# A change to a kernel

A Trainium2 kernel in Tile. Each change is traced through the code before it is run; then its result is given, and at the end why.

## The inputs

From the reference program:

~~~python
D_MODEL = 1024
BATCH = 1
SEQ = 1024
DEPTH = 2
GRID_W = 64
CTX_LEN = 256
N_MOD = 6
EPS = 1e-6
MLA_HEADS = 8
MLA_NOPE = 64
MLA_ROPE = 32
MLA_V = 64
MLA_Q_LORA = 256
MLA_KV_LORA = 128
ROPE_BASE = 10000.0
Q_BLOCK = 128
CONV_CH = 256
CONV_K = 31
HY_CH = 256
HY_ORDER = 2
HY_SHORT_K = 3
HY_EMB = 33
HY_BANDS = 16
HY_HID = 64
HY_DECAY_SLOW = 3.07
HY_DECAY_FAST = 15.35
MLA_OUT = MLA_HEADS * MLA_V
MIX_WIDTH = MLA_OUT + CONV_CH + HY_CH
OFF_KV = MLA_Q_LORA
OFF_CONV = OFF_KV + MLA_KV_LORA + MLA_ROPE
OFF_HY = OFF_CONV + 2 * CONV_CH
IN_COLS = OFF_HY + (HY_ORDER + 1) * HY_CH
N_EXPERTS = 16
EXPERT_FF = 1024
CAPACITY_FACTOR = 2
kernel_name = 'hybrid_mla_conformer_hyena_ec_block'
~~~

The reference program's inputs, by name, type and shape:

~~~text
x: float32 [1, 1024, 1024]
c: float32 [1, 1024]
ctx: float32 [1, 256, 1024]
c_ctx: float32 [1024]
mod_w: float32 [2, 1024, 6144]
mod_b: float32 [2, 6144]
norm1_g: float32 [2, 1024]
w_in: float32 [2, 1024, 1696]
q_a_g: float32 [2, 256]
w_q_b: float32 [2, 256, 768]
kv_a_g: float32 [2, 128]
w_kv_b: float32 [2, 128, 1024]
conv_dw_w: float32 [2, 31, 256]
conv_dw_b: float32 [2, 256]
conv_ln_g: float32 [2, 256]
conv_ln_b: float32 [2, 256]
hy_short_w: float32 [2, 3, 768]
hy_short_b: float32 [2, 768]
hy_w1: float32 [2, 33, 64]
hy_b1: float32 [2, 64]
hy_w2: float32 [2, 64, 64]
hy_b2: float32 [2, 64]
hy_w3: float32 [2, 64, 1024]
hy_sin_freq: float32 [2, 2, 64]
hy_decay: float32 [2, 256]
hy_skip: float32 [2, 2, 256]
group_norm_g: float32 [2, 1024]
w_out: float32 [2, 1024, 1024]
norm2_g: float32 [2, 1024]
router_w: float32 [2, 1024, 16]
w_gate: float32 [2, 16, 1024, 1024]
w_up: float32 [2, 16, 1024, 1024]
w_down: float32 [2, 16, 1024, 1024]
final_norm_g: float32 [1024]
~~~

## The kernel

This version passes the check below. Parts that the changes do not touch are left out, as marked.

~~~python
import math
from contextlib import ExitStack
import numpy as np
import concourse.bass as bass
import concourse.tile as tile
from concourse import bacc as _bacc
from concourse import mybir
from concourse.bass_utils import run_bass_kernel_spmd as _run
from concourse.masks import make_identity
F32 = mybir.dt.float32
F32R = mybir.dt.float32r
U32 = mybir.dt.uint32
AF = mybir.ActivationFunctionType
ALU = mybir.AluOpType
AX = mybir.AxisListType
EPS = 1e-6
ATT_SCALE = 96.0 ** -0.5
NPT = 16
HY0, HYN = 0, 5
PADW = 15 + 1024 + 15 + 256 + 15
def _bc(ap, n):
    return bass.AP(tensor=ap.tensor, offset=ap.offset, ap=[[0, n]] + [list(x) for x in ap.ap])
class Kernel:
    def __init__(self, nc, tc, A, out, es, dbg=None):
        self.nc, self.tc, self.A, self.out, self.dbg = nc, tc, A, out, dbg or {}
        self.T, self.S, self.V, self.G = nc.tensor, nc.scalar, nc.vector, nc.gpsimd
        self.pp = None
        self.dp = es.enter_context(tc.tile_pool(name="dram", bufs=1, space=bass.MemoryType.DRAM))
        self.cp = es.enter_context(tc.tile_pool(name="const", bufs=1))
        self.n = 0
    def pool(self, es, name, bufs=2):
        return es.enter_context(self.tc.tile_pool(name=name, bufs=bufs, reuse_waits="tile"))
    def banks(self, es, **tags):
        assert sum(tags.values()) <= 8
        self.n += 1
        pool = es.enter_context(self.tc.tile_pool(name=f"psum{self.n}", bufs=1, space=bass.MemoryType.PSUM, reuse_waits="tile"))
        def ps(tag, shape=(128, 512)):
            self.n += 1
            return pool.tile(list(shape), F32, name=f"{tag}{self.n}", tag=tag, bufs=tags[tag])
        return ps
    def t(self, pool, shape, dt, tag, bufs=None):
        self.n += 1
        return pool.tile(list(shape), dt, name=f"{tag}_{self.n}", tag=tag, bufs=bufs)
    def dump(self, name, ap):
        if name in self.dbg:
            self.nc.sync.dma_start(self.dbg[name], ap)
    def hilo(self, hi, lo, src, eng=None):
        self.S.activation(hi, src, AF.Copy)
        (eng or self.V).tensor_tensor(lo, src, hi.bitcast(F32), ALU.subtract)
    def mm3(self, out, ah, al, bh, bl, first, last):
        mm = self.T.matmul
        mm(out, ah, bh, start=first, stop=False, skip_group_check=True)
        mm(out, ah, bl, start=False, stop=False, skip_group_check=True)
        mm(out, al, bh, start=False, stop=last, skip_group_check=True)
    def mm(self, out, a, b, first=True, last=True):
        self.T.matmul(out, a, b, start=first, stop=last, skip_group_check=True)
    def rsqrt(self, out, ss):
        n = out.shape[-1]
        self.G.tensor_scalar(out, ss, EPS, None, ALU.add)
        self.G.tensor_tensor(out, out, self.mhalf[: out.shape[0], :n], ALU.pow)
# ... lines 61 to 79 left out
        self.gd = [self.t(d, [8, 2, 128, 3, 256], F32, f"gd{l}") for l in range(2)]
# ... lines 81 to 86 left out
        nc, A, V = self.nc, self.A, self.V
# ... lines 88 to 114 left out
    def sin(self, P, out, x, n):
        V = self.V
        k = self.t(P, [64, n], F32, "sk")
        MAGIC = 12582912.0
# ... lines 119 to 128 left out
    def filter_taps(self, l, F, P, ps):
        nc, A, S, V, G = self.nc, self.A, self.S, self.V, self.G
# ... lines 131 to 151 left out
        wk = (w1, w2)
        chunks = [(c, min(512, npos - c)) for c in range(0, npos, 512)]
        for k in range(2):
            K = 33 if k == 0 else 64
# ... lines 156 to 192 left out
    def spectra(self, F, P, ps, jobs, lo_t, nk, units, mats, er_, n, nrm_i):
        nc, A, S, V, G = self.nc, self.A, self.S, self.V, self.G
        J = []
# ... lines 196 to 214 left out
        for nm, s_, op in (("pe", "p", ALU.add), ("po", "p", ALU.subtract), ("qo", "q", ALU.subtract), ("qe", "q", ALU.add)):
# ... lines 216 to 231 left out
            for un, ex, m, kind, unit in units:
                if un != nm:
                    continue
                W = self.t(P, [128, 2, nk, 128], F32R, "fw", bufs=2)
# ... lines 236 to 251 left out
    def filters(self):
        A = self.A
        with ExitStack() as es:
            M = self.pool(es, "mod", 2)
            F = self.pool(es, "taps", 1)
# ... lines 257 to 261 left out
            with ExitStack() as es2:
                P = self.pool(es2, "mlp", 1)
# ... lines 264 to 271 left out
            P = self.pool(es, "spectra", 2)
# ... lines 273 to 284 left out
    def win(self, l, M):
        nc, A, S, V, G = self.nc, self.A, self.S, self.V, self.G
        last = l == 1
        with ExitStack() as es:
            H = self.pool(es, f"hT{l}", 1)
# ... lines 290 to 294 left out
            with ExitStack() as es2:
                P = self.pool(es2, f"qkv{l}", 2)
# ... lines 297 to 307 left out
                for g0, g1 in ((0, 4), (4, 8), (8, 10)):
                    ctx = g0 == 8
                    N = 128 * (g1 - g0)
                    xs = []
                    for i in range(g0, g1):
                        x = self.t(P, [128, 1024], F32, "xin", bufs=4)
                        if l == 0:
                            src = A["x"][128 * i:128 * i + 128] if not ctx else A["ctx"][128 * (i - 8):128 * (i - 8) + 128]
                        else:
                            src = self.xd[0][128 * i:128 * i + 128]
                        nc.sync.dma_start(x, src)
                        junk = self.t(P, [128, 1024], F32, "junk", bufs=1)
                        st = self.t(P, [128, 1], F32, "st", bufs=4)
# ... lines 321 to 323 left out
                        V.tensor_scalar(x, x, r, None, ALU.mult)
                        xs.append(x)
                    a, b = (2, 3) if ctx else (0, 1)
                    for k in range(8):
                        p = ps("t")
                        for i, x in enumerate(xs):
                            self.T.transpose(p[:, 128 * i:128 * i + 128], x.rearrange("p (f k) -> p k f", k=8)[:, k, :], self.ident)
                        sl = slice(128 * g0, 128 * g0 + N)
# ... lines 332 to 334 left out
                        V.tensor_tensor(hl[:, k, sl], v[:, :N], hh[:, k, sl].bitcast(F32), ALU.subtract)
                    noq = ctx and last
                    c0 = 256 if noq else 0
                    tq = [None if noq and f < 2 else ps("q") for f in range(4)]
                    for i in range(g0, g1):
                        p = ps("mm")
                        for k in range(8):
                            self.mm3(p[:, c0:448], hh[:, k, 128 * i:128 * i + 128], hl[:, k, 128 * i:128 * i + 128],
                                     wh[:, k, c0:448], wl[:, k, c0:448], k == 0, k == 7)
                        st = self.t(P, [128, 2], F32, "st2", bufs=4)
                        r = self.t(P, [128, 2], F32, "rst2", bufs=4)
# ... lines 346 to 351 left out
                        if not noq:
                            S.activation(u[:, 0:256], p[:, 0:256], AF.Copy, scale=r[:, 0:1])
                        S.activation(u[:, 256:384], p[:, 256:384], AF.Copy, scale=r[:, 1:2])
                        if ctx:
                            V.tensor_copy(u[:, 384:416], p[:, 384:416])
# ... lines 357 to 361 left out
                        for f in range(4):
                            if tq[f] is None:
                                continue
                            w = 128 if f < 3 else 32
                            self.T.transpose(tq[f][0:w, 128 * j:128 * j + 128], u[:, 128 * f:128 * f + w], self.ident)
                    for f in range(3):
                        if tq[f] is None:
                            continue
                        dh, dl = (M["qh"][:, f, sl], M["ql"][:, f, sl]) if f < 2 else (M["kvh"][:, sl], M["kvl"][:, sl])
                        S.activation(dh, tq[f][:, :N], AF.Copy, scale=gq[:, f:f + 1])
                        V.scalar_tensor_tensor(dl, tq[f][:, :N], gq[:, f:f + 1], dh.bitcast(F32), ALU.mult, ALU.subtract)
                    S.activation(M["kr"][64:96, sl], tq[3][0:32, :N], AF.Copy)
                    V.tensor_tensor(M["kr"][96:128, sl], tq[3][0:32, :N], M["kr"][64:96, sl].bitcast(F32), ALU.subtract)
            with ExitStack() as es2:
                P = self.pool(es2, f"wfm{l}", 2)
                ps = self.banks(es2, mm=8)
                nc.scalar.dma_start(M["tab"], A["k_tab"])
                sc = self.t(P, [128, 6, 4], F32, "scols", bufs=1)
                nc.sync.dma_start(sc, A["hy_short"][l])
                pad = M["pad"]
                V.memset(pad, 0.0)
                chunks = [(0, 512), (512, 512)] + ([] if last else [(1024, 256)])
                th = None
                for m in range(10):
                    wr = self.t(P, [128, 8, 128], F32, "wfr")
                    nc.sync.dma_start(wr, A["w_fm"][l][m])
                    wh = self.t(P, [128, 8, 128], F32R, "wfh")
                    wl = self.t(P, [128, 8, 128], F32R, "wfl")
                    self.hilo(wh, wl, wr)
                    pss = []
                    for c, N in chunks:
                        p = ps("mm")
                        for k in range(8):
                            self.mm3(p[:, :N], wh[:, k, :], wl[:, k, :], hh[:, k, c:c + N], hl[:, k, c:c + N], k == 0, k == 7)
                        pss.append(p)
                    if m in (0, 2):
                        th = self.t(P, [128, 1280], F32, "th")
# ... lines 399 to 404 left out
                    else:
# ... lines 406 to 415 left out
                        V.scalar_tensor_tensor(b, pss[1][:, 0:1], sc[:, h, 2:3], b, ALU.mult, ALU.add)
                        n = 1024 if last else 1280
                        nc.sync.dma_start(self.zd[l][h][:, :n], z[:, :n])
                nc.sync.dma_start(M["cw"], A["conv_cols"][l])
# ... lines 420 to 422 left out
    def taps(self, l, M, P):
        S, V, G = self.S, self.V, self.G
        n = 1024 if l == 1 else 1024 + 15 + 256
        pad, w, w2 = M["pad"], M["cw"], M["cw2"]
        for k in range(31):
            for ct in range(2):
                a, x = M["cacc"][:, ct, :n], pad[:, ct, k:k + n]
                if k == 0:
                    S.activation(a, x, AF.Identity, bias=w[:, ct, 31:32], scale=w2[:, ct, 0:1])
                elif ct == 1 and k < NPT:
                    t = self.t(P, [128, 1295], F32, "tap", bufs=2)[:, :n]
                    S.activation(t, x, AF.Copy, scale=w2[:, ct, k:k + 1])
                    G.tensor_tensor(a, a, t, ALU.add)
                else:
                    V.scalar_tensor_tensor(a, x, w2[:, ct, k:k + 1], a, ALU.mult, ALU.add)
    def conv(self, l, M, P, ps):
        nc, S, V = self.nc, self.S, self.V
        acc, w2 = M["cacc"], M["cw2"]
        for i in range(10 if l == 0 else 8):
            o = 128 * i if i < 8 else 1039 + 128 * (i - 8)
            p = ps("ha")
            for ct in range(2):
                self.T.transpose(p[:, 128 * ct:128 * ct + 128], acc[:, ct, o:o + 128], self.ident)
            bs = self.t(P, [128, 6], F32, "bs", bufs=2)
            mv = self.t(P, [128, 2], F32, "mv", bufs=2)
            r = self.t(P, [128, 1], F32, "cr", bufs=2)
            V.bn_stats(bs, p[:, 0:256])
            V.bn_aggr(mv, bs)
            self.rsqrt(r, mv[:, 1:2])
            xh = self.t(P, [128, 2, 256], F32, "m1y")[:, 0]
            V.tensor_scalar(xh, p[:, 0:256], mv[:, 0:1], r, ALU.subtract, ALU.mult)
            pb = ps("hx", (128, 2, 128))
            zz = self.t(P, [128, 3, 256], F32, "gt", bufs=2)[:, 0:1].rearrange("p a (b c) -> p (a b) c", b=2)
            for ct in range(2):
                self.T.transpose(pb[:, ct, :], xh[:, 128 * ct:128 * ct + 128], self.ident)
            for ct in range(2):
                S.activation(zz[:, ct, :], pb[:, ct, :], AF.Identity, bias=w2[:, ct, 33:34], scale=w2[:, ct, 32:33])
            th = self.t(P, [128, 2, 256], F32, "m2y")[:, 0].rearrange("p (b c) -> p b c", b=2)
            S.activation(th, zz, AF.Tanh)
            V.scalar_tensor_tensor(zz, th, 1.0, zz, ALU.add, ALU.mult)
            nc.sync.dma_start(self.yd[l][2][0:2, :, 128 * i:128 * i + 128].rearrange("c p t -> p c t"), zz)
    def mla(self, l, M):
        nc, A, S, V, G = self.nc, self.A, self.S, self.V, self.G
        last = l == 1
        with ExitStack() as es:
            P = self.pool(es, f"mla{l}", 2)
            H = self.pool(es, f"hy{l}", 1)
            ps = self.banks(es, s=2, o=1, p=2, hx=1, ha=2)
            tab = M["tab"]
            def operand(nm, n):
                return tuple(self.t(P, [128, n], F32R, f"{nm}{x}", bufs=1) for x in "hl")
            Q3 = {0: operand("Q0", 1024)}
            K2 = [operand("K0", 1280)]
            Q3[2] = operand("Q2", 1024)
            C2 = [] if last else [operand(f"QC{i}", 256) for i in range(2)]
            K2.append(operand("K1", 1280))
            Q3[1] = operand("Q1", 1024)
            def fixed(K, Qs):
                if K:
                    S.activation(K[0][64:96, :], M["kr"][64:96, :].bitcast(F32), AF.Copy)
                    S.activation(K[1][64:96, :], M["kr"][96:128, :].bitcast(F32), AF.Copy)
                    G.memset(K[0][96:128, :].bitcast(F32), 1.0)
                    G.memset(K[1][96:128, :].bitcast(F32), 0.0)
                for Q in Qs:
                    for x in Q:
                        G.memset(x[96:128, :].bitcast(F32), 0.0)
            def values(i):
                wr, wh, wl = (self.t(P, [128, 512], dt, "pt", bufs=6)[:, :256] for dt in (F32, F32R, F32R))
                nc.scalar.dma_start(wr, A["w_v"][l][:, 256 * i:256 * i + 256])
                self.hilo(wh, wl, wr)
                for k in range(10):
                    p = ps("p")[:, :256]
                    s = slice(128 * k, 128 * k + 128)
                    self.mm3(p, M["kvh"][:, s], M["kvl"][:, s], wh, wl, True, True)
                    v = Vt[k] = self.t(P, [128, 256], F32, f"Vt{k}", bufs=1)
                    S.activation(v, p, AF.Copy)
            Vt = [None] * 10
            def queries(h):
                self.queries(P, ps, l, h, M, Q3[h % 3], C2[h % 2] if C2 else None, tab)
            def keys(h):
                self.keys(P, ps, l, h, M, K2[h % 2], Q3[h % 3], C2[h % 2] if C2 else None)
            queries(0)
            fixed(K2[0], [Q3[0]] + C2[:1])
            keys(0)
            fixed(K2[1], [Q3[1]] + C2[1:])
            values(0)
            queries(1)
            keys(1)
            fixed(None, [Q3[2]])
            hy = None
            for h in range(8):
                if h == 4:
                    values(1)
                if h % 2 == 0 and not last:
                    self.attend(P, ps, l, [(h + j, K2[j], C2[j], 0, 256, 1024) for j in range(2)], Vt, range(8, 10))
                if h < 6:
                    queries(h + 2)
                self.attend(P, ps, l, [(h, K2[h % 2], Q3[h % 3], c, 512, c) for c in (0, 512)], Vt, range(10))
                if h < 6:
                    keys(h + 2)
                if h == 0:
                    self.conv(l, M, H, ps)
                if h >= HY0:
                    if hy is None:
                        hy = self.hyena(l, M, H, ps)
                    for _ in range(100 if h == 7 else HYN):
                        if next(hy, 1) == 1:
                            break
    def queries(self, P, ps, l, h, M, Q, QC, tab):
        nc, A, S, V, G = self.nc, self.A, self.S, self.V, self.G
        wr = self.t(M["pool"], [128, 2, 128], F32, "wq")
        nc.scalar.dma_start(wr, A["w_q"][l][h])
        wh = self.t(P, [128, 2, 128], F32R, "wqh", bufs=1)
        wl = self.t(P, [128, 2, 128], F32R, "wql", bufs=1)
        self.hilo(wh, wl, wr)
        for c, N in ((0, 512), (512, 512), (1024, 256))[: 3 if QC else 2]:
            p = ps("p")
            s = slice(c, c + N)
            for k in range(2):
                self.mm3(p[:, :N], wh[:, k, :], wl[:, k, :], M["qh"][:, k, s], M["ql"][:, k, s], k == 0, k == 1)
            if c < 1024:
                tq = self.t(P, [96, 512], F32, "tq", bufs=1)
                t2 = self.t(P, [96, 512], F32, "tq2", bufs=1)
                V.tensor_tensor(tq, p[0:96, :], tab[0:96, s], ALU.mult)
                V.tensor_tensor(t2[64:96, :], p[96:128, :], tab[96:128, s], ALU.mult)
                G.tensor_tensor(tq[64:96, :], tq[64:96, :], t2[64:96, :], ALU.add)
                self.hilo(Q[0][0:96, s], Q[1][0:96, s], tq)
            else:
                self.hilo(QC[0][0:96, :], QC[1][0:96, :], p[0:96, :N])
    def keys(self, P, ps, l, h, M, K, Q, QC):
        nc, A = self.nc, self.A
        wr = self.t(M["pool"], [128, 64], F32, "wk")
        nc.scalar.dma_start(wr, A["w_k"][l][h])
        wh = self.t(P, [128, 64], F32R, "wkh")
        wl = self.t(P, [128, 64], F32R, "wkl")
        self.hilo(wh, wl, wr)
        for c, N in ((0, 512), (512, 512), (1024, 256)):
            p = ps("p")
            s = slice(c, c + N)
            self.mm3(p[0:64, :N], wh, wl, M["kvh"][:, s], M["kvl"][:, s], True, True)
            self.hilo(K[0][0:64, s], K[1][0:64, s], p[0:64, :N])
        self.largest(P, ps, K, Q, 1024, 0, 1280, h == 0)
        if QC:
            self.largest(P, ps, K, QC, 256, 1024, 256, h == 0)
    def largest(self, P, ps, K, Q, nq, k0, nk, first):
        V = self.V
        qt = nq // 128
        kch = [(c, min(512, k0 + nk - c)) for c in range(k0, k0 + nk, 512)]
        mx = self.t(P, [128, 8, 3], F32, "mx")
        for n, (c, N) in enumerate(kch):
            for q in range(qt):
                p = ps("s" if first else "p")
                self.mm(p[:, :N], Q[0][0:96, 128 * q:128 * q + 128], K[0][0:96, c:c + N])
                V.tensor_reduce(mx[:, q, n:n + 1], p[:, :N], AX.X, ALU.max)
        m1 = self.t(P, [128, 8], F32, "m1")
        V.tensor_reduce(m1[:, :qt], mx[:, :qt, :len(kch)], AX.X, ALU.max)
        V.tensor_scalar(m1[:, :qt], m1[:, :qt], -1.0, None, ALU.mult)
        for c in range(0, nq, 512):
            N = min(512, nq - c)
            p = ps("p")
            for q in range(c // 128, (c + N) // 128):
                self.T.transpose(p[0:1, 128 * q - c:128 * q - c + 128], m1[:, q:q + 1], self.ident)
            self.S.activation(Q[0][96:97, c:c + N], p[0:1, :N], AF.Copy)
    def attend(self, P, ps, l, lanes, Vt, kts):
        nc, A, S, V, G = self.nc, self.A, self.S, self.V, self.G
        N = lanes[0][4]
        tail = lanes[0][0] == lanes[1][0] == 7
        oacc = ps("o")
        sums = [[], []]
        def add(eng, a, b):
            sm = self.t(P, [128, 512], F32, "psum", bufs=4)
            eng.tensor_tensor(sm[:, :N], a[:, :N], b[:, :N], ALU.add)
            return sm
        for n, kt in enumerate(kts):
            pts = []
            s = slice(128 * kt, 128 * kt + 128)
            for hd, K, Q, c, _, _ in lanes:
                p = ps("s")
                self.mm3(p[:, :N], K[0][:, s], K[1][:, s], Q[0][:, c:c + N], Q[1][:, c:c + N], True, True)
                pt = self.t(P, [128, 512], F32, "pt", bufs=6)
                S.activation(pt[:, :N], p[:, :N], AF.Exp, scale=ATT_SCALE)
                pts.append(pt)
            for i, pt in enumerate(pts):
                hd = lanes[i][0]
                self.mm(oacc[64 * i:64 * i + 64, :N], Vt[kt][:, 64 * (hd % 4):64 * (hd % 4) + 64], pt[:, :N], n == 0, kt == kts[-1])
            if n % 2 == 0:
                prev = pts
                continue
            for i in range(2):
                sm = add(V if tail and n > 8 else G, prev[i], pts[i])
                if n > 1:
                    sm = add(V if tail and n > 8 else G, sums[i], sm)
                sums[i] = sm
        den = ps("p")
        for i in range(2):
            self.mm(den[64 * i:64 * i + 64, :N], self.ones, sums[i][:, :N])
        rd = self.t(P, [128, 512], F32, "rd", bufs=1)
        V.reciprocal(rd[:, :N], den[:, :N])
        o = rd
        V.tensor_tensor(o[:, :N], oacc[:, :N], rd[:, :N], ALU.mult)
        for i, (hd, _, _, _, _, at) in enumerate(lanes):
            r = 64 * (hd % 2)
            (nc.scalar if tail else nc.sync).dma_start(self.yd[l][hd // 6][hd // 2 % 3][r:r + 64, at:at + N], o[64 * i:64 * i + 64, :N])
    def hyena(self, l, M, P, ps):
        nc, A, S, V, G = self.nc, self.A, self.S, self.V, self.G
        last = l == 1
        n = 1024 if last else 1280
        MP = M["pool"]
        v = self.t(MP, [128, 2, 1295], F32, "cacc")
        G.dma_start(v[:, :, :n], self.zd[l][0:2, :, :n].rearrange("h p t -> p h t"))
        fe = self.t(MP, [128, 1280], F32, "kr")[:, :1024].rearrange("p (c t) -> p c t", c=2)
        pad = self.t(MP, [128, 2, PADW], F32, "pad").rearrange("p a b -> p (a b)")
        EO = pad[:, 0:2048].rearrange("p (c s t) -> p c s t", c=2, s=2)
        cx = pad[:, 2048:2048 + 512].rearrange("p (s c t) -> p s c t", s=2, c=2)
        def table(src):
            t = self.t(P, [128, 2, 512], F32R, "ht", bufs=6)[:, :, :src.shape[2] * src.shape[3]].rearrange("p h (k m) -> p h k m", k=src.shape[2])
            G.dma_start(t, src)
            return t[:, 0], t[:, 1]
        def split(T, p, sl):
            self.hilo(T[(slice(None), 0) + sl], T[(slice(None), 1) + sl], p)
        def product(px, gt, u, w):
            x = px.rearrange("p (s c) -> p s c", s=2)
            m1 = self.t(P, [128, 2, 256], F32, "m1y", bufs=1)[:, :, :w]
            m2 = self.t(P, [128, 2, 256], F32, "m2y", bufs=1)[:, :, :w]
            re = gt[:, 0:3:2, :] if u == 0 else gt[:, 0:1, :].to_broadcast([128, 2, w])
            V.tensor_tensor(m1, x, re, ALU.mult)
            V.tensor_tensor(m2, x[:, ::-1, :], gt[:, 1:2, :].to_broadcast([128, 2, w]), ALU.mult)
            G.tensor_tensor(m1[:, 0], m1[:, 0], m2[:, 0], ALU.add)
            G.tensor_tensor(m1[:, 1], m1[:, 1], m2[:, 1], ALU.subtract)
            yh = self.t(P, [128, 2, 256], F32R, "yh", bufs=1)[:, :, :w]
            yl = self.t(P, [128, 2, 256], F32R, "yl", bufs=1)[:, :, :w]
            self.hilo(yh, yl, m1)
            return yh, yl
        def load_g(u, gd, o, c=slice(0, 256)):
            w = 3 if u == 0 else 2
            g = self.t(P, [128, 3, 256], F32, "gt", bufs=2)[:, :, c]
            G.dma_start(g[:, 0:w, :], gd[u, o, :, 0:w, c])
            return g
        for o in range(2):
            for ct in range(2):
                V.tensor_tensor(fe[:, ct], v[:, ct, 511::-1], v[:, ct, 512:1024], ALU.add)
                V.tensor_tensor(v[:, ct, 0:512], v[:, ct, 0:512], v[:, ct, 1023:511:-1], ALU.subtract)
            for blk, (fw, ci, si) in enumerate(((("C2", "S2"), "C2i", "S2i"), (("C4", "C4"), "C4", "C4"))):
                T = self.t(P, [128, 2, 2, 2, 256], F32R, "hT", bufs=2)
                D = {}
                for nm in fw + (ci, si):
                    if nm not in D:
# ... lines 670 to 685 left out
                pe, oe = ps("ha"), ps("ha")
                for j in range(2):
                    u = 2 * blk + j
                    g = load_g(u, self.gd[l], o)
                    p = ps("hx")
                    c = slice(128 * j, 128 * j + 128)
                    for i, nm in enumerate(fw):
                        for b in range(2):
                            self.mm3(p[:, 256 * i:256 * i + 256], D[nm][0][:, b, c], D[nm][1][:, b, c], T[:, 0, b, i], T[:, 1, b, i], b == 0, b == 1)
                    yh, yl = product(p, g, u, 256)
                    for ct in range(2):
                        c = slice(128 * ct, 128 * ct + 128)
                        for acc, s, Dm in ((pe, 0, D[ci]), (oe, 1, D[si])):
                            self.mm3(acc[:, 256 * ct:256 * ct + 256], yh[:, s, c], yl[:, s, c], Dm[0][:, j, :], Dm[1][:, j, :], j == 0 and ct == 0, j == 1)
                    yield
                for ct in range(2):
                    e, q = EO[:, ct, 0], EO[:, ct, 1]
                    a, b = pe[:, 256 * ct:256 * ct + 256], oe[:, 256 * ct:256 * ct + 256]
                    if blk == 0:
                        S.activation(e[:, 0:256], a, AF.Copy)
                        S.activation(q[:, 0:256], b, AF.Copy)
                    else:
                        V.tensor_tensor(e[:, 511:255:-1], e[:, 0:256], a, ALU.subtract)
# ... lines 709 to 711 left out
            D = [table(A["k_C45"][:, :, b:b + 1, :]) for b in range(4)]
            for ct in range(2):
                T = self.t(P, [128, 2, 4, 2, 128], F32R, "hT", bufs=2)
                for i, src in enumerate((v[:, ct, 0:512], fe[:, ct])):
                    p = ps("hx", (128, 4, 128))
                    for b in range(4):
                        self.T.transpose(p[:, b, :], src[:, 128 * b:128 * b + 128], self.ident)
                    split(T, p, (slice(None), i))
                pP, pQ = ps("ha"), ps("ha")
                for j in range(4):
                    g = load_g(4 + j, self.gd[l], o, slice(128 * ct, 128 * ct + 128))
                    p = ps("hx")[:, 0:256]
                    c = slice(128 * j, 128 * j + 128)
                    for b in range(4):
                        self.mm3(p, D[b][0][:, 0, c], D[b][1][:, 0, c], T[:, 0, b], T[:, 1, b], b == 0, b == 3)
                    yh, yl = product(p, g, 4 + j, 128)
                    for acc, s in ((pQ, 0), (pP, 1)):
                        self.mm3(acc, yh[:, s], yl[:, s], D[j][0][:, 0], D[j][1][:, 0], j == 0, j == 3)
                    yield
                e, q = EO[:, ct, 0], EO[:, ct, 1]
                V.tensor_tensor(e, e, pP[:, ::-1], ALU.add)
                V.tensor_tensor(q, q, pQ, ALU.add)
                y = v[:, ct]
                V.tensor_tensor(y[:, 0:512], e, q, ALU.add)
                V.tensor_tensor(y[:, 1023:511:-1], e, q, ALU.subtract)
# ... lines 737 to 741 left out
            if not last:
                T = self.t(P, [128, 2, 2, 256], F32R, "hT", bufs=2)
# ... lines 744 to 751 left out
                    for ct in range(2):
                        self.T.transpose(p[:, i, 128 * ct:128 * ct + 128], cx[:, i, ct], self.ident)
                split(T, p, ())
                pq = ps("ha")
                for u, (cd, sd, ic, is_, dc_, ds_) in enumerate(((0, 1, 4, 5, 0, 1), (2, 3, 2, 3, 1, 0))):
                    g = load_g(u, self.gdc, o)
                    p = ps("hx")
                    for s, m, i in ((0, cd, dc_), (1, sd, ds_)):
                        self.mm3(p[:, 256 * s:256 * s + 256], dc[m][0], dc[m][1], T[:, 0, i], T[:, 1, i], True, True)
                    yh, yl = product(p, g, u, 256)
                    for ct in range(2):
                        c = slice(128 * ct, 128 * ct + 128)
                        for s, m in ((0, ic), (1, is_)):
                            a = 256 * ct + 128 * (s if u == 0 else 1 - s)
                            self.mm3(pq[:, a:a + 128], yh[:, s, c], yl[:, s, c], dc[m][0], dc[m][1], u == 0 and s == 0 and ct == 0, u == 1)
                    yield
                x = self.t(P, [128, 512], F32, "hg", bufs=1).rearrange("p (c t) -> p c t", c=2)
                G.dma_start(x, self.zd[l][2 + 2 * o:4 + 2 * o, :, 1024:1280].rearrange("h p t -> p h t"))
                for ct in range(2):
                    a = cx[:, 0, ct]
                    S.activation(a, pq[:, 256 * ct + 128:256 * ct + 256], AF.Copy)
                    b = pq[:, 256 * ct:256 * ct + 128]
                    y = v[:, ct, 1024:1280]
# ... lines 775 to 779 left out
    def wout(self, l, R):
        nc, A, S, V, G = self.nc, self.A, self.S, self.V, self.G
        last = l == 1
        nt = 8 if last else 10
        with ExitStack() as es:
            PO = self.pool(es, f"woo{l}", 1)
            P = self.pool(es, f"wo{l}", 2)
            PR = self.pool(es, f"worows{l}", 1)
            PW = self.pool(es, f"woraw{l}", 1)
            PJ = PR if last else P
# ... lines 790 to 792 left out
            rows = {}
            for s in range(1 if last else 2):
                for v in (2, 4, 3):
                    r = self.t(PR, [128, 1024], F32, f"row{v}_{s}", bufs=1)
                    nc.gpsimd.dma_start(r, _bc(self.modd[l][v, s], 128))
                    rows[v, s] = r
            wh, wl = ([self.t(PW if k > 5 - l and x == "l" else PO, [128, 1024], F32R, f"wo{x}{k}", bufs=1) for k in range(8)] for x in "hl")
            rw = self.t(PW, [128, 8, 32], F32, "rw", bufs=1)
            V.memset(rw, 0.0)
# ... lines 802 to 804 left out
            for k in range(8):
                wr = self.t(PW, [128, 1024], F32, "wor", bufs=5)
                nc.sync.dma_start(wr, A["w_o"][l][:, k, :])
                S.activation(wh[k], wr, AF.Copy, scale=gn[:, k:k + 1])
                V.scalar_tensor_tensor(wl[k], wr, gn[:, k:k + 1], wh[k].bitcast(F32), ALU.mult, ALU.subtract)
            for i in list(range(8, nt)) + list(range(8)):
                s = int(i >= 8)
                if i % 2 == 0:
                    y, yh, yl = (self.t(P, [128, 8, 256], dt, f"{nm}{i // 2 % 2}", bufs=1) for nm, dt in (("yin", F32), ("yhh", F32R), ("yll", F32R)))
                    for j, a, b in ((2, 4, 8), (0, 0, 3), (1, 3, 4)):
                        nc.sync.dma_start(y[:, a:b], self.yd[l][j].rearrange("k p t -> p k t")[:, :, 128 * i:128 * i + 256])
                        self.hilo(yh[:, a:b], yl[:, a:b], y[:, a:b])
                    sq3 = self.t(P, [128, 4, 256], F32, "ysq3", bufs=1)
                    sq = self.t(P, [128, 4, 256], F32, "ysq", bufs=1)
# ... lines 819 to 828 left out
                for g in range(3):
                    self.mm(pst[:, g:g + 1], sq3[:, g, c:c + 128], self.ones[:, 0:1])
                for g, (a, b, w) in enumerate(groups):
                    V.tensor_scalar(st[:, g:g + 1], pst[:, g:g + 1], 1.0 / w, None, ALU.mult)
                r = self.t(P, [128, 3], F32, "rst3")
                self.rsqrt(r, st)
                x = self.t(P, [128, 1024], F32, "xres", bufs=2)
                if l == 0:
                    src = A["x"][128 * i:128 * i + 128] if not s else A["ctx"][128 * (i - 8):128 * (i - 8) + 128]
                else:
                    src = self.xd[0][128 * i:128 * i + 128]
                nc.sync.dma_start(x, src)
                for c2 in range(2):
                    d = slice(512 * c2, 512 * c2 + 512)
                    pg = []
                    for a, b, _ in (groups[1], groups[2], groups[0]):
                        p = ps("mm")
                        for k in range(a, b):
                            self.mm3(p, yh[:, k, c:c + 128], yl[:, k, c:c + 128], wh[k][:, d], wl[k][:, d], k == a, k == b - 1)
                        pg.append(p)
                    t1 = self.t(P, [128, 512], F32, "wt1")
                    S.activation(t1, pg[0], AF.Copy, scale=r[:, 1:2])
                    V.scalar_tensor_tensor(t1, pg[1], r[:, 2:3], t1, ALU.mult, ALU.add)
                    V.scalar_tensor_tensor(t1, pg[2], r[:, 0:1], t1, ALU.mult, ALU.add)
# ... lines 853 to 865 left out
                for b in range(2):
                    p = ps("tp", (128, 4, 128))
                    for k in range(4):
                        self.T.transpose(p[:, k, :], h.rearrange("p (f k) -> p k f", k=8)[:, 4 * b + k, :], self.ident)
                    S.activation(hT[:, 4 * b:4 * b + 4, :], p, AF.Copy)
                pl = ps("rt")
                for k in range(8):
# ... lines 873 to 884 left out
    def route(self, l, R, ps, tag, s, ar, wk):
        nc, A, S, V, G = self.nc, self.A, self.S, self.V, self.G
# ... lines 887 to 890 left out
        mx = self.t(R["pool"], [128, nt], F32, f"rmx{s}")
        row = lambda x: x.unsqueeze(2).to_broadcast([128, nt, 16])
        V.tensor_reduce(mx, lg, AX.X, ALU.max)
        V.tensor_tensor(aff, lg, row(mx), ALU.subtract)
# ... lines 895 to 905 left out
        for r in range(cap // 8):
            src = ar if r == 0 else wk
            V.max(m8, src)
            V.match_replace(wk, m8, src, -1.0)
# ... lines 910 to 915 left out
        chosen = V.tensor_copy(R["slot"][:, ts, :].rearrange("p a b -> p (a b)"), p[:, :16 * nt])
# ... lines 917 to 922 left out
    def moe(self, l, R):
        nc, A, S, V, G = self.nc, self.A, self.S, self.V, self.G
        last = l == 1
        with ExitStack() as es:
            P = self.pool(es, f"moe{l}", 2)
# ... lines 928 to 938 left out
            E = [dict() for _ in range(16)]
# ... lines 940 to 976 left out
            def tokens(e):
                d = E[e]
                xh = self.t(P, [128, 8, 128], F32R, "xh")
                xl = self.t(P, [128, 8, 128], F32R, "xl")
                for b in range(2):
                    p = ps("dt", (128, 4, 128))
                    for k in range(4):
                        self.T.transpose(p[:, k, :], d["xg"].rearrange("p (f k) -> p k f", k=8)[:, 4 * b + k, :], self.ident)
                    self.hilo(xh[:, 4 * b:4 * b + 4, :], xl[:, 4 * b:4 * b + 4, :], p)
                d["x"] = (xh, xl)
                if not last and e > 0:
                    tokens_ctx(e)
            def tokens_ctx(e):
                d = E[e]
                d["xc"] = self.t(P, [128, 8, 32], F32, "xcT")
                p = ps("dt")
                for k in range(8):
                    self.T.transpose(p[:, 32 * k:32 * k + 32], d["xgc"].rearrange("p (f k) -> p k f", k=8)[:, k, :], self.ident[0:32, 0:32])
                S.activation(d["xc"].rearrange("p a b -> p (a b)"), p[:, 0:256], AF.Copy)
            def weights(nm, e, kh):
                w = self.t(P, [128, 4, 1024], F32, "raw", bufs=6 if last else 4)
                nc.sync.dma_start(w, A[nm][l, e].rearrange("(p k) n -> p k n", k=8)[:, 4 * kh:4 * kh + 4, :])
                return w
            def product(w, kh, x, accs):
                for kk in range(4):
                    wh = self.t(P, [128, 1024], F32R, "mwh", bufs=6)
                    wl = self.t(P, [128, 1024], F32R, "mwl", bufs=6)
                    self.hilo(wh, wl, w[:, kk, :])
                    k = 4 * kh + kk
                    for c in range(2):
                        d = slice(512 * c, 512 * c + 512)
                        self.mm3(accs[c], x[0][:, k, :], x[1][:, k, :], wh[:, d], wl[:, d], k == 0, k == 7)
            def raw(e, m, kh):
                return E[e]["raw"][m + (2 * kh if e == 0 else 0)]
            def up(e, kh, m):
                d = E[e]
                if kh == 0:
                    d.setdefault("acc", []).append([ps("acc") for _ in range(2)])
                if e > 0:
                    if m == 0:
                        d["raw"] = []
                    d["raw"].append(weights(("w_gate", "w_up")[m], e, kh))
                product(raw(e, m, kh), kh, d["x"], d["acc"][m])
            def up_ctx(e, kh):
                d = E[e]
                if kh == 0:
                    d["pc"] = ps("cx")
                for kk in range(4):
                    k = 4 * kh + kk
                    for m in range(2):
                        for c in range(2):
                            r = 32 * (2 * m + c)
                            self.mm(d["pc"][r:r + 32, :], d["xc"][:, k, :], raw(e, m, kh)[:, kk, 512 * c:512 * c + 512], k == 0, k == 7)
# ... lines 1030 to 1125 left out
    def final(self):
        nc, A, S, V, G = self.nc, self.A, self.S, self.V, self.G
        with ExitStack() as es:
            P = self.pool(es, "fin", 4)
# ... lines 1130 to 1142 left out
    def run(self, stop=None):
# ... lines 1144 to 1148 left out
        for l in range(2):
            with ExitStack() as es:
                MP = self.pool(es, f"mix{l}", 1)
                M = {"qh": self.t(MP, [128, 2, 1280], F32R, "qh"), "ql": self.t(MP, [128, 2, 1280], F32R, "ql"),
# ... lines 1153 to 1164 left out
            with ExitStack() as es:
                RP = self.pool(es, f"rt{l}", 1)
                R = {"pool": RP, "lg": self.t(RP, [128, 10, 16], F32, "lg"), "aff": self.t(RP, [128, 10, 16], F32, "aff"),
# ... lines 1168 to 1176 left out
def _r12(a):
    m, e = np.frexp(a)
    return np.ldexp(np.rint(np.ldexp(m, 12)), e - 12).astype(np.float32)
def _parts(a):
    hi = _r12(a)
    lo = _r12(a - hi.astype(np.float64))
    return hi, lo
def _mat(a):
    t, f = a.shape
    return np.stack([p.reshape(t // 128, 128, f).transpose(1, 0, 2) for p in _parts(a)], axis=1).copy()
def _constants():
# ... lines 1188 to 1205 left out
    k["k_iota"] = np.tile(ii(1, 129, dtype=np.float32), (128, 1))
    k["k_tid"] = ii(1280, dtype=np.float32).reshape(10, 128).T.copy()
    k["k_half"] = np.repeat(ii(2, dtype=np.float32), 32)[:, None].copy()
    row, col = np.repeat(ii(16, dtype=np.float32), 64), np.tile(ii(64, dtype=np.float32), 16)
# ... lines 1210 to 1214 left out
    tab = np.ones((128, 1024), np.float32)
# ... lines 1216 to 1263 left out
    def dct(h):
        t, m = ii(h)[:, None], ii(h)[None]
        c4 = np.cos(pi * (((2 * t + 1) * (2 * m + 1)) % (8 * h)) / (4 * h))
        s4 = np.sin(pi * (((2 * t + 1) * (2 * m + 1)) % (8 * h)) / (4 * h))
        c2 = np.cos(pi * (((2 * t + 1) * m) % (4 * h)) / (2 * h))
        mm = np.where(m == 0, h, m)
        s2 = np.sin(pi * (((2 * t + 1) * mm) % (4 * h)) / (2 * h))
        c2i, s2i = c2.T.copy(), s2.T.copy()
        c2i[0] *= 0.5
        s2i[0] *= 0.5
        return c4, s4, c2, s2, c2i, s2i
# ... lines 1275 to 1281 left out
_SWAP = np.concatenate([np.concatenate([ii + 8 + np.arange(8), ii + np.arange(8)]) for ii in (0, 16)])
def arrays(**I):
    I = {k: np.ascontiguousarray(np.asarray(v)) for k, v in I.items()}
    L = 2
# ... lines 1286 to 1291 left out
    kr = 384
# ... lines 1293 to 1297 left out
    wq = I["w_q_b"].reshape(L, 2, 128, 8, 96)
    wq = np.concatenate([wq, wq[..., 64:96][..., _SWAP]], axis=-1)
# ... lines 1300 to 1314 left out
def kernel(**inputs):
    a = arrays(**inputs)
    nc = _bacc.Bacc("TRN2", target_bir_lowering=False, num_devices=1)
    A = {n: nc.dram_tensor(f"in_{n}_dram", v.shape, mybir.dt.from_np(v.dtype), kind="ExternalInput").ap()
         for n, v in a.items()}
    out = nc.dram_tensor("out_0_dram", (1, 1024, 1024), F32, kind="ExternalOutput").ap()
    with tile.TileContext(nc, schedule_with_timeline_sim=True) as tc, ExitStack() as es:
        Kernel(nc, tc, A, out.rearrange("b t f -> (b t) f"), es).run()
    r = _run(nc, [{f"in_{n}_dram": v for n, v in a.items()}], core_ids=[0])
    return r.results[0]["out_0_dram"]
~~~

## The check

Each version is built for the chip and then run in the instruction-level simulator with its race detector on. The run must end, and the outputs must be finite and agree with the reference within bounds. A version can fail by a data race, a semaphore race, a deadlock, NaN or inf, wrong values, a read of memory that it has not written, or a refusal by the build. The simulator fills memory that was never written with NaN and refuses most reads of bytes that still belong to an earlier tile. Tile gives a tile its slot at its first write; tiles of one tag take their slots in the order in which the code first writes them, while other ready work may be reordered; a deadlock over slots is found when the kernel is built.

## Change 1, to the kernel above

~~~diff
--- before.py
+++ after.py
@@ -452,7 +452,7 @@
             xh = self.t(P, [128, 2, 256], F32, "m1y")[:, 0]
             V.tensor_scalar(xh, p[:, 0:256], mv[:, 0:1], r, ALU.subtract, ALU.mult)
             pb = ps("hx", (128, 2, 128))
-            zz = self.t(P, [128, 3, 256], F32, "gt", bufs=2)[:, 0:1].rearrange("p a (b c) -> p (a b) c", b=2)
+            zz = self.t(P, [128, 2, 256], F32, "gt", bufs=2)[:, 0:1].rearrange("p a (b c) -> p (a b) c", b=2)
             for ct in range(2):
                 self.T.transpose(pb[:, ct, :], xh[:, 128 * ct:128 * ct + 128], self.ident)
             for ct in range(2):
@@ -471,20 +471,18 @@
             tab = M["tab"]
             def operand(nm, n):
                 return tuple(self.t(P, [128, n], F32R, f"{nm}{x}", bufs=1) for x in "hl")
-            Q3 = {0: operand("Q0", 1024)}
-            K2 = [operand("K0", 1280)]
-            Q3[2] = operand("Q2", 1024)
-            C2 = [] if last else [operand(f"QC{i}", 256) for i in range(2)]
-            K2.append(operand("K1", 1280))
-            Q3[1] = operand("Q1", 1024)
-            def fixed(K, Qs):
-                if K:
-                    S.activation(K[0][64:96, :], M["kr"][64:96, :].bitcast(F32), AF.Copy)
-                    S.activation(K[1][64:96, :], M["kr"][96:128, :].bitcast(F32), AF.Copy)
-                    G.memset(K[0][96:128, :].bitcast(F32), 1.0)
-                    G.memset(K[1][96:128, :].bitcast(F32), 0.0)
-                for Q in Qs:
-                    for x in Q:
+            K3, Q3, C3 = {}, {}, {}
+            for i in (0, 2, 1):
+                K3[i], Q3[i] = operand(f"K{i}", 1280), operand(f"Q{i}", 1024)
+                C3[i] = None if last else operand(f"QC{i}", 256)
+            def fixed(i):
+                K = K3[i]
+                S.activation(K[0][64:96, :], M["kr"][64:96, :].bitcast(F32), AF.Copy)
+                S.activation(K[1][64:96, :], M["kr"][96:128, :].bitcast(F32), AF.Copy)
+                G.memset(K[0][96:128, :].bitcast(F32), 1.0)
+                G.memset(K[1][96:128, :].bitcast(F32), 0.0)
+                for Q in (Q3[i], C3[i]):
+                    for x in Q or ():
                         G.memset(x[96:128, :].bitcast(F32), 0.0)
             def values(i):
                 wr, wh, wl = (self.t(P, [128, 512], dt, "pt", bufs=6)[:, :256] for dt in (F32, F32R, F32R))
@@ -497,29 +495,24 @@
                     v = Vt[k] = self.t(P, [128, 256], F32, f"Vt{k}", bufs=1)
                     S.activation(v, p, AF.Copy)
             Vt = [None] * 10
-            def queries(h):
-                self.queries(P, ps, l, h, M, Q3[h % 3], C2[h % 2] if C2 else None, tab)
-            def keys(h):
-                self.keys(P, ps, l, h, M, K2[h % 2], Q3[h % 3], C2[h % 2] if C2 else None)
-            queries(0)
-            fixed(K2[0], [Q3[0]] + C2[:1])
-            keys(0)
-            fixed(K2[1], [Q3[1]] + C2[1:])
+            def prepare(h):
+                i = h % 3
+                if h < 3:
+                    fixed(i)
+                self.queries(P, ps, l, h, M, Q3[i], C3[i], tab)
+                self.keys(P, ps, l, h, M, K3[i], Q3[i], C3[i])
+            prepare(0)
             values(0)
-            queries(1)
-            keys(1)
-            fixed(None, [Q3[2]])
+            prepare(1)
             hy = None
             for h in range(8):
                 if h == 4:
                     values(1)
+                if h < 6:
+                    prepare(h + 2)
+                self.attend(P, ps, l, [(h, K3[h % 3], Q3[h % 3], c, 512, c) for c in (0, 512)], Vt, range(10))
                 if h % 2 == 0 and not last:
-                    self.attend(P, ps, l, [(h + j, K2[j], C2[j], 0, 256, 1024) for j in range(2)], Vt, range(8, 10))
-                if h < 6:
-                    queries(h + 2)
-                self.attend(P, ps, l, [(h, K2[h % 2], Q3[h % 3], c, 512, c) for c in (0, 512)], Vt, range(10))
-                if h < 6:
-                    keys(h + 2)
+                    self.attend(P, ps, l, [(h + j, K3[(h + j) % 3], C3[(h + j) % 3], 0, 256, 1024) for j in range(2)], Vt, range(8, 10))
                 if h == 0:
                     self.conv(l, M, H, ps)
                 if h >= HY0:
@@ -553,8 +546,8 @@
         nc, A = self.nc, self.A
         wr = self.t(M["pool"], [128, 64], F32, "wk")
         nc.scalar.dma_start(wr, A["w_k"][l][h])
-        wh = self.t(P, [128, 64], F32R, "wkh")
-        wl = self.t(P, [128, 64], F32R, "wkl")
+        wh = self.t(P, [128, 64], F32R, "wkh", bufs=1)
+        wl = self.t(P, [128, 64], F32R, "wkl", bufs=1)
         self.hilo(wh, wl, wr)
         for c, N in ((0, 512), (512, 512), (1024, 256)):
             p = ps("p")
@@ -590,7 +583,7 @@
         oacc = ps("o")
         sums = [[], []]
         def add(eng, a, b):
-            sm = self.t(P, [128, 512], F32, "psum", bufs=4)
+            sm = self.t(P, [128, 512], F32, "psum", bufs=3)
             eng.tensor_tensor(sm[:, :N], a[:, :N], b[:, :N], ALU.add)
             return sm
         for n, kt in enumerate(kts):
@@ -613,7 +606,7 @@
                 if n > 1:
                     sm = add(V if tail and n > 8 else G, sums[i], sm)
                 sums[i] = sm
-        den = ps("p")
+        den = ps("s")
         for i in range(2):
             self.mm(den[64 * i:64 * i + 64, :N], self.ones, sums[i][:, :N])
         rd = self.t(P, [128, 512], F32, "rd", bufs=1)
@@ -635,17 +628,21 @@
         EO = pad[:, 0:2048].rearrange("p (c s t) -> p c s t", c=2, s=2)
         cx = pad[:, 2048:2048 + 512].rearrange("p (s c t) -> p s c t", s=2, c=2)
         def table(src):
-            t = self.t(P, [128, 2, 512], F32R, "ht", bufs=6)[:, :, :src.shape[2] * src.shape[3]].rearrange("p h (k m) -> p h k m", k=src.shape[2])
+            t = self.t(P, [128, 2, 512], F32R, "ht", bufs=4)[:, :, :src.shape[2] * src.shape[3]].rearrange("p h (k m) -> p h k m", k=src.shape[2])
             G.dma_start(t, src)
             return t[:, 0], t[:, 1]
         def split(T, p, sl):
             self.hilo(T[(slice(None), 0) + sl], T[(slice(None), 1) + sl], p)
-        def product(px, gt, u, w):
+        def product(px, gt, w):
             x = px.rearrange("p (s c) -> p s c", s=2)
             m1 = self.t(P, [128, 2, 256], F32, "m1y", bufs=1)[:, :, :w]
             m2 = self.t(P, [128, 2, 256], F32, "m2y", bufs=1)[:, :, :w]
-            re = gt[:, 0:3:2, :] if u == 0 else gt[:, 0:1, :].to_broadcast([128, 2, w])
-            V.tensor_tensor(m1, x, re, ALU.mult)
+            gt, rs = gt
+            if rs is None:
+                V.tensor_tensor(m1, x, gt[:, 0:1].to_broadcast([128, 2, w]), ALU.mult)
+            else:
+                V.tensor_tensor(m1[:, 0], x[:, 0], gt[:, 0], ALU.mult)
+                V.tensor_tensor(m1[:, 1], x[:, 1], rs, ALU.mult)
             V.tensor_tensor(m2, x[:, ::-1, :], gt[:, 1:2, :].to_broadcast([128, 2, w]), ALU.mult)
             G.tensor_tensor(m1[:, 0], m1[:, 0], m2[:, 0], ALU.add)
             G.tensor_tensor(m1[:, 1], m1[:, 1], m2[:, 1], ALU.subtract)
@@ -654,10 +651,13 @@
             self.hilo(yh, yl, m1)
             return yh, yl
         def load_g(u, gd, o, c=slice(0, 256)):
-            w = 3 if u == 0 else 2
-            g = self.t(P, [128, 3, 256], F32, "gt", bufs=2)[:, :, c]
-            G.dma_start(g[:, 0:w, :], gd[u, o, :, 0:w, c])
-            return g
+            g = self.t(P, [128, 2, 256], F32, "gt", bufs=2)[:, :, c]
+            G.dma_start(g, gd[u, o, :, 0:2, c])
+            if u > 0:
+                return g, None
+            g3 = self.t(P, [128, 256], F32, "gt3", bufs=1)
+            G.dma_start(g3, gd[u, o, :, 2, c])
+            return g, g3
         for o in range(2):
             for ct in range(2):
                 V.tensor_tensor(fe[:, ct], v[:, ct, 511::-1], v[:, ct, 512:1024], ALU.add)
@@ -692,7 +692,7 @@
                     for i, nm in enumerate(fw):
                         for b in range(2):
                             self.mm3(p[:, 256 * i:256 * i + 256], D[nm][0][:, b, c], D[nm][1][:, b, c], T[:, 0, b, i], T[:, 1, b, i], b == 0, b == 1)
-                    yh, yl = product(p, g, u, 256)
+                    yh, yl = product(p, g, 256)
                     for ct in range(2):
                         c = slice(128 * ct, 128 * ct + 128)
                         for acc, s, Dm in ((pe, 0, D[ci]), (oe, 1, D[si])):
@@ -724,7 +724,7 @@
                     c = slice(128 * j, 128 * j + 128)
                     for b in range(4):
                         self.mm3(p, D[b][0][:, 0, c], D[b][1][:, 0, c], T[:, 0, b], T[:, 1, b], b == 0, b == 3)
-                    yh, yl = product(p, g, 4 + j, 128)
+                    yh, yl = product(p, g, 128)
                     for acc, s in ((pQ, 0), (pP, 1)):
                         self.mm3(acc, yh[:, s], yl[:, s], D[j][0][:, 0], D[j][1][:, 0], j == 0, j == 3)
                     yield
@@ -758,7 +758,7 @@
                     p = ps("hx")
                     for s, m, i in ((0, cd, dc_), (1, sd, ds_)):
                         self.mm3(p[:, 256 * s:256 * s + 256], dc[m][0], dc[m][1], T[:, 0, i], T[:, 1, i], True, True)
-                    yh, yl = product(p, g, u, 256)
+                    yh, yl = product(p, g, 256)
                     for ct in range(2):
                         c = slice(128 * ct, 128 * ct + 128)
                         for s, m in ((0, ic), (1, is_)):
~~~

### Trace

1. The hunks in order.
   - `conv`: the `zz` tile of tag `gt` shrinks from [128, 3, 256] to [128, 2, 256].
   - `mla` setup: two K pairs and two QC pairs become three each (`K3`, `C3`, index `h % 3`), and `fixed(i)` fills one set.
   - `mla` loop: `queries` and `keys` merge into `prepare(h)`, called two heads ahead; the context `attend` moves after the main one.
   - `keys`: `wkh` and `wkl` drop to one slot.
   - `attend`: tag `psum` (an SBUF tag) drops from 4 slots to 3; `den` moves from PSUM tag `p` to tag `s`.
   - `hyena`: tag `ht` drops from 6 to 4; `product` loses `u`; `load_g` loads two planes into `gt` and the third into a new tag `gt3`.
   - Three call sites of `product` follow.

2. The `conv` tile: `zz` takes `[:, 0:1]`, one plane of 256, then splits it into 2 × 128. A second plane suffices for the sliced shape, and `zz[:, ct, :]` stays [128, 128]. This closes on the slice itself.

3. Head buffers: does `prepare(h + 2)` overwrite operands still needed? At h = 0 the loop calls `prepare(2)`, writing set 2, while `attend` uses set 0 and the context lanes use sets 0 and 1. At h = 4, `prepare(6)` writes set 0; the lanes are 4 % 3 = 1 and 5 % 3 = 2. At h = 6 nothing is prepared; lanes 6 and 7 use sets 0 and 1, written by `prepare(6)` and `prepare(7)`. The three residues h, h+1, h+2 always differ.

4. Initial bytes: who writes rows 64 to 127 before use? `fixed(i)` runs for h < 3 ahead of `self.queries`, so sets 0, 1 and 2 each get K rows 64:96 from `M["kr"]`, K rows 96:128, and zeros in Q rows 96:128. Afterwards `S.activation(Q[0][96:97, c:c + N], ...)` in `largest` rewrites row 96 only; `queries` writes 0:96 and `keys` writes K rows 0:64. Those fills survive until the end. With `last`, `C3[i]` is None and `for x in Q or ()` skips it.

5. `M["kr"]` is replaced by `fe` in `hyena`, which takes tag `kr` again. The last reader of the old tile is `fixed(2)` inside `prepare(2)` at h = 0. `self.hyena(...)` is first advanced later in that same iteration, so the reader is traced before the new tile is written. No stale read arises.

6. `values(1)` at h = 4 replaces each `Vt{k}` slot. Heads 0 to 3 finished their main and context attends by h = 3 (context for 2 and 3 at h = 2), and at h = 4 and 6 the lanes are 4 to 7, using `hd % 4`. The replacement therefore falls between the two halves in code order.

7. `wkh` and `wkl` with one slot: the next head's tiles wait for the previous head's three `mm3` groups, which depend on nothing later. This is a performance cost only.

8. Tag `psum` with three slots. The lines are
   `sm = add(V if tail and n > 8 else G, prev[i], pts[i])`,
   `if n > 1:` `sm = add(V if tail and n > 8 else G, sums[i], sm)`, and `sums[i] = sm`.
   Each `add` makes a new tile and writes it by `eng.tensor_tensor(sm[:, :N], a[:, :N], b[:, :N], ALU.add)`. Trip by trip for the main attend, with `kts = range(10)`:
   - n = 0: `prev = pts`, no tile.
   - n = 1, i = 0: tile a, kept as `sums[0]`. i = 1: tile b, kept as `sums[1]`. Two slots held.
   - n = 2: `prev` only.
   - n = 3, i = 0: first `add` writes tile c. Three slots held. The second `add` reads a and c and writes tile d.

9. Can tile d get a slot? Tile a is read by the very instruction that writes d, so its release comes after that instruction. Tile c is in the same position. Tile b is `sums[1]`, whose next reader is the second `add` for i = 1, traced after d. Could that reader run first, out of order? It writes tile f, of the same tag, and tiles of one tag are first written in code order, so f comes after d. All three slots are therefore held until d is written, and d needs one of them.

10. Would four slots have served? There d takes the fourth, a and c are then released, e and f take those two, and b and e follow. The peak is exactly four. Three is one below the peak, with no in-place form: `add` always calls `self.t` and never writes into `a` or `b`. The cycle does not depend on timing.

11. Does any earlier attend escape? The context call uses `range(8, 10)`, so n is 0 and 1 and it allocates just two tiles. But the main call at h = 0 comes first now, and its n = 3 meets the cycle at once. The earlier tiles of the tag are none, so no leftover slot helps.

12. `den = ps("s")`: tag `s` has two banks. Its last two scores are released after their `Exp` reads, which need `pt` slots only, and nothing in them waits for `den`. That closes by itself.

13. `product` and `load_g`: for u = 0 the old form used planes 0 and 2 through `gt[:, 0:3:2, :]`; the new one uses `gt[:, 0]` and `g3` filled from `gd[u, o, :, 2, c]`. At u = 0 the default c is 256 wide, matching [128, 256]. For u > 0, `gt[:, 0:1]` broadcasts as before. The values agree.

14. `ht` with 4 slots: C2, S2, C2i and S2i are four names, and `D = [table(...) for b in range(4)]` holds four. The lines that build `dc` are left out, so its number of live tables is not judged.

15. Space, layer 0: growth is 10240 (K2) + 2048 (QC2) + 1024 (`gt3`) = 13312 bytes. Savings are 512 (`wkh`, `wkl`) + 2048 (`psum`) + 8192 (`ht`) + 2048 (`gt`) = 12800 bytes. The net is +512 bytes per partition; the full total includes left-out tiles and cannot be formed. Layer 1 has no QC and ends 1536 bytes lower.

16. Ranking: the slot cycle on tag `psum` in step 9 holds on every schedule, at n = 3 of the first main attend. The 512-byte growth is only a possibility, and the unseen `dc` would come later in the code. The forecast is that the build finds a deadlock over the `psum` slots.

Verdict before the run: it deadlocks (chance of passing: 3 in 100).

### Result

The version deadlocked.

~~~text
DeadlockException: Deadlock detected!
Tile psum_877_4288 (needed by I-4289, InstTensorTensor from kernel.py::587) is waiting for a slot of tag 'psum' of pool 'mla0' (bufs=3); all of that tag's slots are held by psum_866_4254, psum_867_4256, psum_876_4286.
Tile pt_893_4334 (needed by I-4335, InstActivation from kernel.py::596) is waiting for a slot of tag 'pt' of pool 'mla0' (bufs=6); all of that tag's slots are held by pt_871_4268, pt_875_4282, pt_881_4298, pt_883_4304, pt_885_4312, pt_887_4318.
Tile s896_4344 (needed by I-4345, InstMatmult from kernel.py::52) is waiting for a slot of tag 's' of pool 'psum668' (bufs=2); all of that tag's slots are held by s892_4330, s894_4336.
Tile wk_1398_6161 (needed by I-6162, InstDMACopy from kernel.py::548) is waiting for a slot of tag 'wk' of pool 'mix0' (bufs=1); all of that tag's slots are held by wk_1226_5529.
Tile wkh_1227_5531 (needed by I-5533, InstActivation from kernel.py::48) is waiting for a slot of tag 'wkh' of pool 'mla0' (bufs=1); all of that tag's slots are held by wkh_1080_4995.
Tile tq_1076_4977 (needed by I-4979, InstTensorTensor from kernel.py::539) is waiting for a slot of tag 'tq' of pool 'mla0' (bufs=1); all of that tag's slots are held by tq_1073_4963.
Tile p1082_4999 (needed by I-5000, InstMatmult from kernel.py::52) is waiting for a slot of tag 'p' of pool 'psum668' (bufs=2); all of that tag's slots are held by p1075_4970, p1078_4984.
Tile wq_1566_6771 (needed by I-6772, InstDMACopy from kernel.py::527) is waiting for a slot of tag 'wq' of pool 'mix0' (bufs=1); all of that tag's slots are held by wq_1388_6118.
Tile wqh_1389_6120 (needed by I-6122, InstActivation from kernel.py::48) is waiting for a slot of tag 'wqh' of pool 'mla0' (bufs=1); all of that tag's slots are held by wqh_1217_5488.
[cut]
~~~

## Trying a fix

Step 9 found this cycle: `psum_866_4254`, `psum_867_4256` and `psum_876_4286` are its tiles a, b and c, and waiting `psum_877_4288` is d. The change to `bufs=3` set it off. A repair must need no d; adding in place into c keeps the three-slot saving.

~~~diff
--- before.py
+++ after.py
@@ -605,5 +605,5 @@
                 sm = add(V if tail and n > 8 else G, prev[i], pts[i])
                 if n > 1:
-                    sm = add(V if tail and n > 8 else G, sums[i], sm)
+                    (V if tail and n > 8 else G).tensor_tensor(sm[:, :N], sums[i][:, :N], sm[:, :N], ALU.add)
                 sums[i] = sm
         den = ps("s")
~~~

The running sum now lands in c, so a is released before the other lane takes its slot, and the peak is three. Input and output are the same elements, and the addition order is unchanged. No tile is added. What remains is what the deadlock may have hidden: left-out lines that build `dc` from four `ht` slots. These weigh moderately against a pass. Chance of passing: 77 in 100.

The patched version passed the check.

The run confirms that the adding in place removes the slot cycle with three slots, and the check found no other fault behind it; the patched version was not run on a chip. The patch cures the fault for the check and keeps all of the change. With three slots and both sums held, the next call's pair sum for its second lane waits for a matmul of `den`. Tile d as such need not go, contrary to what was said before the run: restoring `bufs=4` would also remove the cycle, for 2048 bytes per partition. That form was not run, and whether it fits in layer 0 cannot be told from the printed lines.

## Why change 1 failed

The deciding rule is Tile's slot order, given with the check: tiles of one tag are first written in code order, so a release that depends on the waiting tile's own first write (tiles a and c) or on a later tile's (tile b) cannot come in time. The code supplies the count, because `add` takes a new tile each time. Before the change, `bufs=4` matched the peak exactly and protected these lines.

On a chip. The build stops while the instructions are being ordered, so no program exists and nothing reaches a chip.

The trace in hindsight. The forecast of a deadlock over the `psum` slots was right, and steps 8 and 9 decided it. Step 10's peak of four agrees with the old `bufs=4`, and step 15's 13312 − 12800 = +512 bytes recounts correctly.

Step 14 left `dc` unjudged because its lines are left out, and step 5 took the `kr` tile's tag from `hyena`, since the dict that makes it is only partly printed. The patched version keeps three operand sets, four `ht` slots, `gt3` and `den = ps("s")`, so the doubts over space, the table count and the moved `den` are settled for that version.

To carry over. When a change lowers `bufs` of a tag, take each first write of a tile of that tag in code order, and count the new tile with the earlier ones whose last use is that write or has to wait for it. Here that is both lanes' sums, the pair sum and the output. In-place accumulation changes that count.
